# A change to a kernel

A Trainium2 kernel in Tile for eight cores. Each change is traced through the code before it is run; then its result is given, and at the end why.

## The inputs

From the reference program:

~~~python
D_MODEL = 1024
BATCH = 1
SEQ = 1024
DEPTH = 1
MEM_LEN = 256
NORM_EPS = 1e-6
GDN_HEADS = 8
GDN_DK = 128
GDN_DV = 128
GDN_CONV = 4
GDN_CHUNK = 64
DIFF_HEADS = 8
DIFF_DH = 64
DIFF_Q_BLOCK = 128
MEM_HEADS = 4
MEM_DH = 256
N_BRANCH = 3
GDN_W = GDN_HEADS * GDN_DV
GDN_QKV_W = 2 * GDN_HEADS * GDN_DK + GDN_W
DIFF_W = DIFF_HEADS * 2 * DIFF_DH
MEM_W = MEM_HEADS * MEM_DH
IN_SPLITS = (GDN_QKV_W, GDN_HEADS, GDN_HEADS, GDN_W, DIFF_W, DIFF_W, DIFF_W, DIFF_W, MEM_W, MEM_W, N_BRANCH * D_MODEL)
IN_COLS = sum(IN_SPLITS)
kernel_name = "hybrid_gdn_diffattn_memxattn_gated_merge"
_drawn_inputs = setup_float32
def setup_float32(seed: int = 0) -> dict:
    key = jax.random.key(0)
    ks = jax.random.split(key, 20)
    f32 = jnp.float32
    nrm = lambda k, shape, scale: jax.random.normal(k, shape, f32) * scale
    x = nrm(ks[0], (BATCH, SEQ, D_MODEL), 1.0)
    mem = nrm(ks[1], (BATCH, MEM_LEN, D_MODEL), 1.0)
    pre_norm_w = 1.0 + nrm(ks[2], (DEPTH, D_MODEL), 0.02)
    post_norm_w = 1.0 + nrm(ks[3], (DEPTH, D_MODEL), 0.02)
    w_in = nrm(ks[4], (DEPTH, D_MODEL, IN_COLS), D_MODEL ** -0.5)
    gdn_conv_w = nrm(ks[5], (DEPTH, GDN_CONV, GDN_QKV_W), GDN_CONV ** -0.5)
    gdn_a_log = jnp.log(jax.random.uniform(ks[6], (DEPTH, GDN_HEADS), f32, 1.0, 16.0))
    dt = jnp.exp(jax.random.uniform(ks[7], (DEPTH, GDN_HEADS), f32, math.log(1e-3), math.log(1e-1)))
    gdn_dt_bias = dt + jnp.log(-jnp.expm1(-dt))
    gdn_norm_w = 1.0 + nrm(ks[8], (DEPTH, GDN_DV), 0.02)
    diff_lambda = nrm(ks[9], (DEPTH, 4, DIFF_DH), 0.1)
    diff_norm_w = 1.0 + nrm(ks[10], (DEPTH, 2 * DIFF_DH), 0.02)
    mem_norm_w = 1.0 + nrm(ks[11], (DEPTH, D_MODEL), 0.02)
    w_mem_kv = nrm(ks[12], (DEPTH, D_MODEL, 2 * MEM_W), D_MODEL ** -0.5)
    w_br_gdn = nrm(ks[13], (DEPTH, GDN_W, D_MODEL), GDN_W ** -0.5)
    w_br_diff = nrm(ks[14], (DEPTH, DIFF_W, D_MODEL), DIFF_W ** -0.5)
    w_br_mem = nrm(ks[15], (DEPTH, MEM_W, D_MODEL), MEM_W ** -0.5)
    w_out = nrm(ks[16], (DEPTH, D_MODEL, D_MODEL), D_MODEL ** -0.5)
    return {"x": x, "mem": mem, "pre_norm_w": pre_norm_w, "post_norm_w": post_norm_w, "w_in": w_in, "gdn_conv_w": gdn_conv_w, "gdn_a_log": gdn_a_log, "gdn_dt_bias": gdn_dt_bias, "gdn_norm_w": gdn_norm_w, "diff_lambda": diff_lambda, "diff_norm_w": diff_norm_w, "mem_norm_w": mem_norm_w, "w_mem_kv": w_mem_kv, "w_br_gdn": w_br_gdn, "w_br_diff": w_br_diff, "w_br_mem": w_br_mem, "w_out": w_out}
def setup_float32(seed=0):
    import zlib
    import numpy as np
    out = dict(_drawn_inputs(seed))
    spreads = {}
    factors = {'post_norm_w': 4.244,
     'gdn_norm_w': 4.863,
     'diff_lambda': 5.746,
     'diff_norm_w': 5.578,
     'mem_norm_w': 8.0}
    for name, (base, spread) in spreads.items():
        noise = np.random.default_rng([zlib.crc32(name.encode()), seed]).standard_normal(out[name].shape)
        drawn = base * np.exp(spread * noise) if base else spread * noise
        out[name] = __import__('jax').numpy.asarray(drawn.astype(out[name].dtype))
    for name, factor in factors.items():
        out[name] = (out[name] * factor).astype(out[name].dtype)
    return out
def setup_inputs():
    return {k: jnp.asarray(v).astype(jnp.bfloat16) for k, v in setup_float32(0).items()}
~~~

## The kernel

This version passes the check below. Parts that the changes do not touch are left out, as marked.

~~~python
import math
import numpy as np
import ml_dtypes
import concourse.bass as bass
from concourse import mybir
from concourse.libnrt import (
    PhysicalAddress,
    TRN2_NUM_CORES_PER_NODE,
    get_dma_mask_from_physical,
    logical_to_physical_core_id,
)
from concourse.kernels.custom_comms.operand import DstId, remote_transfer
BF = mybir.dt.bfloat16
F32 = mybir.dt.float32
AF = mybir.ActivationFunctionType
ALU = mybir.AluOpType
AX = mybir.AxisListType.X
GROUPS = [list(range(8))]
EPS = 1e-6
def input_shard_spec():
    return {}
def _tables():
    i = np.arange(128)
    cols = [np.eye(128)]
    cols.append(np.where(i[None, :] > i[:, None], -1e30, 0.0))
    cols.append((i[:, None] > i[None, :]).astype(np.float64))
    cols.append((i[None, :] >= i[:, None]).astype(np.float64))
    for b in (2, 4, 8, 16, 32, 64):
        j, n = i[:, None], i[None, :]
        ok = (j // (2 * b) == n // (2 * b)) & (j % (2 * b) < b) & (n % (2 * b) >= b)
        cols.append(-ok.astype(np.float64))
    n, j = i[:, None], i[None, :]
    cols.append(-((j // 2 == n // 2) & (j % 2 == 0) & (n % 2 == 1)).astype(np.float64))
    cb = np.concatenate(cols, axis=1).astype(ml_dtypes.bfloat16)
    u = (i[:, None] <= i[None, :]).astype(np.float32)
# ... lines 36 to 41 left out
    bias[8, :, 0:2] = 1.0
    return cb, u, bias.astype(ml_dtypes.bfloat16)
def kernel(tc, ins, outs):
    nc = tc.nc
    V, S, G, T = nc.vector, nc.scalar, nc.gpsimd, nc.tensor
    SP = nc.sync
    x = ins["x"]
    w_in = ins["w_in"]
    out = outs[0]
    pid = nc.partition_id()
    cb_np, u_np, bias_np = _tables()
    cb_d = nc.inline_tensor(cb_np, name="cb_tab")
    u_d = nc.inline_tensor(u_np, name="u_tab")
    bias_d = nc.inline_tensor(bias_np, name="bias_tab")
    with (
        tc.sbuf_pool(name="wb", bufs=7) as wb,
        tc.sbuf_pool(name="cst", bufs=1) as cst,
        tc.sbuf_pool(name="tp", bufs=12) as tp,
        tc.sbuf_pool(name="f4", bufs=2) as f4p,
        tc.sbuf_pool(name="wk1", bufs=1) as wk1,
        tc.sbuf_pool(name="m4", bufs=2) as m4,
        tc.sbuf_pool(name="up", bufs=3) as up,
        tc.sbuf_pool(name="wk", bufs=2) as wk,
        tc.psum_pool(name="g", bufs=3) as g_pool,
        tc.psum_pool(name="pj", bufs=2) as pj_pool,
        tc.psum_pool(name="sc", bufs=1) as sc_pool,
        tc.psum_pool(name="sm", bufs=1) as sm_pool,
    ):
        def wtile(name):
            return wb.tile([128, 8, 512], BF, name=name, tag="wbig")
        def c2k(name, shape=[128, 8, 128], dt=BF):
            return cst.tile(shape, dt, name=name)
        def t2k(name):
            return tp.tile([128, 8, 128], BF, name=name, tag="t")
        def u2k(name, shape=[128, 8, 128]):
            return up.tile(shape, BF, name=name, tag="u")
        def f4(name, shape=[128, 8, 128], dt=F32):
            return f4p.tile(shape, dt, name=name, tag="f4")
        def pj(name="pjt"):
            return pj_pool.tile([128, 512], F32, name=name, tag="pj")
        def gt(name, shape=[128, 4, 128], dt=F32):
            return g_pool.tile(shape, dt, name=name, tag="g")
        def sct(name):
            return sc_pool.tile([128, 1024], F32, name=name, tag="sc")
        def smt(name, shape=[128, 8, 128]):
            return sm_pool.tile(shape, BF, name=name, tag="sm")
        def small(name, n=8, dt=F32):
            return cst.tile([128, n], dt, name=name)
        f2 = lambda t: t[:].rearrange("p a b -> p (a b)")
        flat = lambda ap: ap.rearrange("p a b -> p (a b)")
        flip = [0]
        def evac(o, i):
            flip[0] ^= 1
            if flip[0]:
                S.copy(o, i)
            else:
                V.tensor_copy(o, i)
        cb = cst.tile([128, 11, 128], BF, name="cb")
        ident, causal, strictL, upI = cb[:, 0, :], cb[:, 1, :], cb[:, 2, :], cb[:, 3, :]
        one_t = cst.tile([128, 1], BF, name="one_t")
        V.memset(one_t[:], 1.0)
        ones = one_t[:, 0:1]
        onesb = ones.to_broadcast([128, 128])
        lvl = {l: cb[:, 3 + l, :] for l in range(1, 7)}
        neg1 = cb[:, 10, :]
        xts = [wb.tile([128, 4, 1024], BF, name=f"xt{a}", tag="wbig") for a in range(2)]
        hT = cst.tile([128, 8, 1024], BF, name="hT")
        xr = x[0].rearrange("(t p) d -> p t d", p=128)
        wT3 = wb.tile([128, 3, 8, 128], BF, name="wT3", tag="wbig")
        wDK = wb.tile([128, 2, 8, 128], BF, name="wDK", tag="wbig")
        wR = wb.tile([128, 8, 384], BF, name="wR", tag="wbig")
        wTn = lambda n_: wT3[:, n_, :, :] if n_ < 3 else wDK[:, n_ - 3, :, :]
        prowA = cst.tile([8, 128], BF, name="prowA")
        prowB = cst.tile([12, 128], BF, name="prowB")
        prowC = cst.tile([10, 128], BF, name="prowC")
# ... lines 117 to 121 left out
        wab = cst.tile([128, 8, 16], BF, name="wab")
        u32 = cst.tile([128, 128], F32, name="u32")
        lamb = cst.tile([128, 2, 2, 64], BF, name="lamb")
        def load_x(a):
            SP.dma_start(xts[a // 2][:, 2 * (a % 2) : 2 * (a % 2) + 2, :], xr[:, 2 * a : 2 * a + 2, :])
        def load_w(dst, base, mult, width, eng=SP):
            eng.dma_start(
                dst,
                w_in[0, :, bass.ds(pid * mult + base, width)].rearrange("(k p) c -> p k c", p=128),
            )
        load_x(0)
        SP.dma_start(cb[:, 0, :], cb_d[:, 0:128])
        SP.dma_start(prowA[:], ins["pre_norm_w"][0].rearrange("(k p) -> k p", p=128))
        load_x(1)
        load_w(wTn(1), 1024, 128, 128)
        load_x(2)
        load_x(3)
        for n_ in range(3):
            SP.dma_start(
                prowB[4 * n_ : 4 * n_ + 4, :], ins["gdn_conv_w"][0, :, bass.ds(pid * 128 + 1024 * n_, 128)]
            )
        load_w(wTn(0), 0, 128, 128)
        load_w(wTn(2), 2048, 128, 128)
        SP.dma_start(wab[:], w_in[0, :, 3072:3088].rearrange("(k p) c -> p k c", p=128))
        SP.dma_start(adb[:, 0:1], ins["gdn_a_log"][0, bass.ds(pid, 1)].partition_broadcast(128))
        SP.dma_start(adb[:, 1:2], ins["gdn_dt_bias"][0, bass.ds(pid, 1)].partition_broadcast(128))
        SP.dma_start(u32[:], u_d[:, :])
        SP.dma_start(cb[:, 1:11, :], cb_d[:, 128:1408].rearrange("p (a b) -> p a b", b=128))
        load_w(wTn(3), 4112, 128, 128)
        load_w(wTn(4), 5136, 128, 128)
        load_w(wR[:, :, 0:128], 3088, 128, 128)
        load_w(wR[:, :, 128:256], 7184, 128, 128)
        load_w(wR[:, :, 256:384], 6160, 128, 128)
        SP.dma_start(prowC[0:8, :], ins["mem_norm_w"][0].rearrange("(k p) -> k p", p=128))
        SP.dma_start(prowC[8:9, :], ins["gdn_norm_w"][0].unsqueeze(0))
        SP.dma_start(prowC[9:10, :], ins["diff_norm_w"][0].unsqueeze(0))
        SP.dma_start(lamb[:], ins["diff_lambda"][0].rearrange("(a b) d -> a b d", a=2).partition_broadcast(128))
        kA = c2k("kA")
        qA = c2k("qA")
        kB = c2k("kB")
        qB = c2k("qB")
        bsl = bias_d[bass.ds(pid, 1), 0, :, :].rearrange("a r s -> (a r) s")
        SP.dma_start(f2(kA)[64:128, :], bsl)
        SP.dma_start(f2(kB)[0:64, :], bsl)
        SP.dma_start(f2(qA)[64:128, :], bias_d[8, 1, :, :])
        SP.dma_start(f2(qB)[0:64, :], bias_d[8, 1, :, :])
        memt = m4.tile([128, 2, 1024], BF, name="memt", tag="m4")
        SP.dma_start(memt[:], ins["mem"][0].rearrange("(t p) d -> p t d", p=128))
        hid = pid // 2
        par = pid % 2
        wkv = wtile("wkv")
        wkvd = ins["w_mem_kv"][0].rearrange("(k p) c -> p k c", p=128)
        SP.dma_start(wkv[:, :, 0:256], wkvd[:, :, bass.ds(hid * 256, 256)])
        SP.dma_start(wkv[:, :, 256:512], wkvd[:, :, bass.ds(hid * 256 + 1024, 256)])
        wmq = wtile("wmq")
        wir = w_in[0].rearrange("(k p) c -> p k c", p=128)
        SP.dma_start(wmq[:, :, 0:256], wir[:, :, bass.ds(hid * 256 + 8208, 256)])
        SP.dma_start(wmq[:, :, 256:512], wir[:, :, bass.ds(hid * 256 + 9232, 256)])
        mhalf = small("mhalf", 8)
        V.memset(mhalf[:], -0.5)
        def rsqrt(dst, src, n):
            G.tensor_tensor(dst, src, mhalf[:, 0:n], ALU.pow)
        rcv = {key: c2k(f"rcv_{key}") for key in ("gdn", "diff", "mem")}
        oT_gdn = c2k("oT_gdn")
        y = c2k("y")
        fo = c2k("fo")
        oT_diff = c2k("oT_diff")
        Zt = {1: rcv["gdn"], 2: oT_gdn, 3: y, 4: fo, 5: oT_diff}
        def columns(dst, rows, n):
            pt = smt("ptc", [128, 128])
            T.transpose(pt[:, 0:n], rows[:], ident[0:n, 0:n])
            V.tensor_copy(dst[:], pt[:, 0:n])
# ... lines 194 to 197 left out
        Rb = cst.tile([128, 1024], BF, name="Rb")
        pre = []
        for n_ in range(3):
            p_ = tp.tile([128, 1028], BF, name=f"pre{n_}", tag="t")
            V.memset(p_[:, 0:4], 0.0)
            pre.append(p_)
        def rows(pr):
            return xts[pr // 2][:, 2 * (pr % 2) : 2 * (pr % 2) + 2, :]
        def square(pr, st):
            if st:
                junk = wk.tile([128, 1024], BF, name="junkd", tag="pd")
            else:
                junk = wk1.tile([128, 1024], BF, name="junk", tag="junk")
            xv = rows(pr)[:, st, :]
            c = 2 * pr + st
            if st:
                V.scalar_tensor_tensor(junk[:], xv, 1.0, xv, ALU.mult, ALU.mult, accum_out=ss[:, c : c + 1])
            else:
                S.activation(junk[:], xv, AF.Square, accum_out=ss[:, c : c + 1])
        def turn(pr):
            pts = []
            for kh in range(2):
                pt = gt("pt", [128, 4, 256], BF)
                for kk_ in range(4):
                    k = 4 * kh + kk_
                    for st in range(2):
                        T.transpose(
                            pt[:, kk_, st * 128 : st * 128 + 128], rows(pr)[:, st, k * 128 : (k + 1) * 128], ident
                        )
                pts.append(pt)
            return pts
        def turned(pr, pts):
            cols = slice(pr * 256, pr * 256 + 256)
            V.tensor_tensor(
                hT[:, 0:4, cols], pts[0][:], prew[:, 0:4].unsqueeze(2).to_broadcast([128, 4, 256]), ALU.mult
            )
            for kk_ in range(4):
                S.activation(hT[:, 4 + kk_, cols], pts[1][:, kk_, :], AF.Copy, scale=prew[:, 4 + kk_ : 5 + kk_])
        def rstd(hf):
            sl = slice(4 * hf, 4 * hf + 4)
            V.tensor_scalar(m2[:, sl], ss[:, sl], 1.0 / 1024, EPS, ALU.mult, ALU.add)
            rsqrt(rs[:, sl], m2[:, sl], 4)
        def spread(hf):
            dg = wk.tile([128, 4, 128], BF, name="dg", tag="dg")
            for st in range(4):
                V.tensor_scalar(dg[:, st, :], ident, rs[:, 4 * hf + st : 4 * hf + st + 1], None, ALU.mult)
            rp = sct("rp")
            T.matmul(rp[:, 0:512], onesb, flat(dg[:]), start=True, stop=True)
            S.copy(Rb[:, hf * 512 : hf * 512 + 512], rp[:, 0:512])
        def project(n_, half, ps, ks):
            for k in ks:
                T.matmul(ps[:], wTn(n_)[:, k, :], hT[:, k, half * 512 : half * 512 + 512], start=k == 0, stop=k == 7)
        def projected(n_, half, ps):
            V.tensor_tensor(
                pre[n_][:, 4 + half * 512 : 4 + half * 512 + 512], ps[:], Rb[:, half * 512 : half * 512 + 512], ALU.mult
            )
        s2k = t2k("s2k")
# ... lines 255 to 260 left out
        A = t2k("A")
        X = t2k("X")
        XT = t2k("XT")
# ... lines 264 to 267 left out
        def silu2(dst, ps):
            th = wk.tile([128, 512], BF, name="cth", tag="cth")
            S.activation(th[:], ps, AF.Tanh, scale=0.5)
            V.scalar_tensor_tensor(dst, th[:], 1.0, ps, ALU.add, ALU.mult)
        def conv_rows(n_, hf, dst):
            cps = gt("cps")
            for c in range(4):
                o = 1 + (4 * hf + c) * 128
                for t in range(4):
                    T.matmul(cps[:, c, :], pre[n_][:, o + t : o + t + 128], diag[:, 4 * n_ + t, :], start=t == 0, stop=t == 3)
            silu2(flat(dst[:, 4 * hf : 4 * hf + 4, :]), flat(cps[:]))
        bc4 = lambda ap: ap.unsqueeze(2).to_broadcast([128, 4, 128])
        halves = [(hf, slice(4 * hf, 4 * hf + 4)) for hf in range(2)]
        def norm_k(hf):
            cs = slice(4 * hf, 4 * hf + 4)
            V.tensor_tensor(sq[:, cs, :], s2k[:, cs, :], s2k[:, cs, :], ALU.mult)
            V.tensor_reduce(ssq[:, cs], sq[:, cs, :], AX, ALU.add)
            V.tensor_scalar(rr[:, cs], ssq[:, cs], 4 * EPS, None, ALU.add)
            rsqrt(rr[:, cs], rr[:, cs], 4)
        def scaled_k(hf):
            for c in range(4 * hf, 4 * hf + 4):
                V.tensor_scalar(kn[:, c, :], s2k[:, c, :], rr[:, c : c + 1], None, ALU.mult)
        EG = t2k("EG")
# ... lines 291 to 294 left out
        E = t2k("E")
        EL = t2k("EL")
        EU = t2k("EU")
        def spread_g(hf):
            Gb = gt("Gb")
            for c in range(4):
                T.matmul(Gb[:, c, :], g[:, 4 * hf + c : 4 * hf + c + 1].to_broadcast([128, 128]), u32[:], start=True, stop=True)
            return Gb
        def decay(hf, Gb):
            cs = slice(4 * hf, 4 * hf + 4)
            V.tensor_tensor(aD[:, cs, :], Gb[:], Gc[:, cs].unsqueeze(2).to_broadcast([128, 4, 128]), ALU.subtract)
            V.tensor_tensor(kdl[:, cs], Gb[:, :, 127], Gc[:, cs], ALU.subtract)
            S.activation(EG[:, cs, :], Gb[:], AF.Exp)
            S.activation(gl[:, cs], Gb[:, :, 127], AF.Exp)
            V.scalar_tensor_tensor(flat(aD[:, cs, :]), flat(aD[:, cs, :]), -1.0, flat(aD[:, cs, :]), ALU.mult, ALU.max)
            S.activation(E[:, cs, :], aD[:, cs, :], AF.Exp, scale=-1.0)
            G.tensor_tensor(EL[:, cs, :], E[:, cs, :], strictL.unsqueeze(1).to_broadcast([128, 4, 128]), ALU.mult)
        def turn_k(hf, cs):
            pt = gt("pt2", [128, 4, 128], BF)
            for c in range(4):
                T.transpose(pt[:, c, :], kn[:, 4 * hf + c, :], ident)
            S.copy(kT[:, cs, :], pt[:])
        def pair_k(hf, cs):
            kk = gt("kk")
            for c in range(4):
                T.matmul(kk[:, c, :], kT[:, 4 * hf + c, :], kT[:, 4 * hf + c, :], start=True, stop=True)
            for c in range(4):
                ci = 4 * hf + c
                V.scalar_tensor_tensor(A[:, ci, :], kk[:, c, :], beta[:, ci : ci + 1], EL[:, ci, :], ALU.mult, ALU.mult)
            V.tensor_tensor(X[:, cs, :], A[:, cs, :], neg1.unsqueeze(1).to_broadcast([128, 4, 128]), ALU.mult)
            V.tensor_tensor(X[:, cs, :], X[:, cs, :], ident.unsqueeze(1).to_broadcast([128, 4, 128]), ALU.add)
        def turn_x(hf, cs):
            pt = gt("pt3", [128, 4, 128], BF)
            for c in range(4):
                T.transpose(pt[:, c, :], X[:, 4 * hf + c, :], ident)
            return S.copy(XT[:, cs, :], pt[:])
        ET = mybir.EngineType
# ... lines 332 to 369 left out
        diag = cst.tile([128, 12, 128], BF, name="diag")
        for n_ in (1, 0, 2):
# ... lines 372 to 379 left out
        ab = cst.tile([128, 8, 2], F32, name="ab")
        am, aab, ex, thb, ln = small("am"), small("aab"), small("ex"), small("thb"), small("ln")
        sp, g, beta, bq = small("sp"), small("g"), small("beta"), small("bq")
        eal, Gc, eG, be = small("eal", 1), small("Gc"), small("eG"), small("be")
# ... lines 384 to 441 left out
        def scale_k(hf):
            cs = slice(4 * hf, 4 * hf + 4)
            G.tensor_tensor(vbk[:, cs, 128:256], kn[:, cs, :], bc4(be[:, cs]), ALU.mult)
            G.tensor_tensor(kd[:, cs, :], kn[:, cs, :], bc4(kds[:, cs]), ALU.mult)
            G.tensor_tensor(dgl[:, cs, :], ident.unsqueeze(1).to_broadcast([128, 4, 128]), bc4(gl[:, cs]), ALU.mult)
        def do_v(hf):
            cs = slice(4 * hf, 4 * hf + 4)
            conv_rows(2, hf, s2v)
            G.tensor_tensor(vbk[:, cs, 0:128], s2v[:, cs, :], bc4(bq[:, cs]), ALU.mult)
        def do_q(hf):
            cs = slice(4 * hf, 4 * hf + 4)
            ps = gt("qps")
            for t in range(4):
                T.matmul(flat(ps[:]), diag[:, t, :], pre[0][:, 1 + hf * 512 + t : 1 + hf * 512 + t + 512], start=t == 0, stop=t == 3)
            silu2(flat(qT[:, cs, :]), flat(ps[:]))
            G.tensor_tensor(sqq[:, cs, :], qT[:, cs, :], qT[:, cs, :], ALU.mult)
            G.tensor_tensor(qdT[:, cs, :], qT[:, cs, :], EG[:, cs, :], ALU.mult)
        def do_aq(hf):
            cs = slice(4 * hf, 4 * hf + 4)
            kq = gt("kq")
            for c in range(4):
                T.matmul(kq[:, c, :], kT[:, 4 * hf + c, :], qT[:, 4 * hf + c, :], start=True, stop=True)
            V.tensor_tensor(AqT[:, cs, :], kq[:], EU[:, cs, :], ALU.mult)
            qn2 = gt("qn2")
            for c in range(4):
                T.matmul(qn2[:, 0, c : c + 1], sqq[:, 4 * hf + c, :], ones, start=True, stop=True)
            V.tensor_scalar(wq[:, cs], qn2[:, 0, 0:4], 128.0 * EPS, 4.0 * EPS * 128.0 * EPS, ALU.mult, ALU.add)
        with tc.issue_after(pool_mark.ins):
            scale_k(0)
            scale_k(1)
        between = {1: (do_v, 0), 2: (do_v, 1), 3: (do_q, 0), 4: (do_q, 1), 5: (do_aq, 0), 6: (do_aq, 1)}
        def colsel(ap, b, part):
            return ap.rearrange("p (m t b) -> p m t b", t=2, b=b)[:, :, part, :]
        def colsel4(ap, b, part):
            return ap.rearrange("p c (m t b) -> p c m t b", t=2, b=b)[:, :, :, part, :]
        for l in range(1, 7):
            b = 2**l
            m = 64 // b
            packed = lambda ap: ap.rearrange("p c (m b) -> p c m b", b=b)
            packed1 = lambda ap: ap.rearrange("p (m b) -> p m b", b=b)
            msk = colsel(lvl[l], b, 1).unsqueeze(1).to_broadcast([128, 4, m, b])
            Z = Zt[l] if l < 6 else t2k("Z6")
            for hf, cs in halves:
# ... lines 485 to 505 left out
        MT = t2k("MT")
        PT = t2k("PT")
# ... lines 508 to 514 left out
        for hf in range(2):
            cs = slice(4 * hf, 4 * hf + 4)
            mp = gt("mp")
            for c in range(4):
# ... lines 519 to 530 left out
        def step(c):
            ps = gt("sps")
            T.matmul(ps[:, 0, :], kd[:, c, :], uw[:, c, 0:128], start=True, stop=False)
            T.matmul(ps[:, 0, :], MT[:, c, :], St[:, c, :], start=False, stop=True)
            V.tensor_copy(St[:, c + 1, :], ps[:, 0, :])
        N = TRN2_NUM_CORES_PER_NODE
        phys = [[logical_to_physical_core_id(lg, nd, trn_type="TRN2") for lg in range(N)] for nd in range(4)]
        def a2a(src, name):
            dst = rcv[name]
            with tc.collective(replica_groups=GROUPS, shared_outs=[dst[:]], sems=1, stream=name) as cc:
                (recv,) = cc.sems
                for arm in tc.SwitchCoreId([mybir.EngineType.Pool], n=4 * N):
                    lg = arm.logical
                    me = lg % 8
                    table = phys[arm.node_id_4]
                    peers = []
                    for r in range(8):
                        to = table[lg - me + r]
                        mask = get_dma_mask_from_physical(int(arm) % N, to)
                        peers.append((bin(mask).count("1"), r, to, mask))
                    taken = 0
                    transfers = []
                    for _, r, to, mask in sorted(peers):
                        free = [e for e in range(16) if (mask & ~taken) >> e & 1][:2]
                        assert len(free) == 2
                        mine = sum(1 << e for e in free)
                        taken |= mine
                        pa = PhysicalAddress.from_phys(to)
                        transfers.append(
                            remote_transfer(
                                dst_ids=[DstId(rid=pa.rid, pnc=pa.pnc)],
                                dma_engine_mask=mine,
                                remote_sem=recv.sem,
                                src=src[:, r, :],
                                dst=dst[:, me, :],
                            )
                        )
                    cc.remote_dma_fused(transfers)
                cc.wait_inc(recv, 16, acquire=[dst[:]])
        for n_, (da, db, sc_) in ((3, (qA, qB, 0.125)), (4, (kA, kB, 1.0))):
            for half in range(2):
                ps = pj()
                for k in range(8):
                    T.matmul(ps[:], wTn(n_)[:, k, :], hT[:, k, half * 512 : half * 512 + 512], start=k == 0, stop=k == 7)
                hs_ = slice(half * 512, half * 512 + 512)
                V.scalar_tensor_tensor(f2(da)[0:64, hs_], ps[0:64, :], sc_, Rb[0:64, hs_], ALU.mult, ALU.mult)
                V.scalar_tensor_tensor(f2(db)[64:128, hs_], ps[64:128, :], sc_, Rb[64:128, hs_], ALU.mult, ALU.mult)
        zz = cst.tile([128, 8, 256], BF, name="zz")
        zs, dzs = zz[:, :, 0:128], zz[:, :, 128:256]
        vd = c2k("vd")
        for st2 in range(2):
            ps = pj()
            for s4 in range(4):
                st = 4 * st2 + s4
                for k in range(8):
                    T.matmul(ps[:, s4 * 128 : s4 * 128 + 128], hT[:, k, st * 128 : (st + 1) * 128], wR[:, k, 256:384], start=k == 0, stop=k == 7)
            for s4 in range(4):
                st = 4 * st2 + s4
                S.mul(vd[:, st, :], ps[:, s4 * 128 : s4 * 128 + 128], rs[:, st : st + 1])
        hsel = cst.tile([128, 8, 512], BF, name="hsel")
        with tc.high_priority(offset=-4000):
            with tc.issue_after(pool_mark.ins):
                for k in range(8):
                    G.tensor_tensor(
                        hsel[:, k, :].rearrange("p (r j) -> p r j", r=8),
                        hT[:, k, :].rearrange("p (r j) -> p r j", r=8)[:, :, bass.ds(par * 64, 64)],
                        Rb[:].rearrange("p (r j) -> p r j", r=8)[:, :, bass.ds(par * 64, 64)],
                        ALU.mult,
                    )
            ms = small("ms", 2)
            dgm = wk.tile([128, 4, 128], BF, name="dgm", tag="dg")
            for st in range(2):
                junk = wk1.tile([128, 1024], BF, name="junk", tag="junk")
                with tc.issue_after(act_mark.ins):
                    S.activation(junk[:], memt[:, st, :], AF.Square, accum_out=ms[:, st : st + 1])
            V.tensor_scalar(ms[:], ms[:], 1.0 / 1024, EPS, ALU.mult, ALU.add)
# ... lines 607 to 609 left out
            mT = m4.tile([128, 8, 256], BF, name="mT", tag="m4")
            for k2 in range(4):
                pt = pj("ptm")
                for kk_ in range(2):
                    k = 2 * k2 + kk_
                    for st in range(2):
                        T.matmul(pt[:, kk_ * 256 + st * 128 : kk_ * 256 + st * 128 + 128], memt[:, st, k * 128 : (k + 1) * 128], dgm[:, st, :], start=True, stop=True)
                for kk_ in range(2):
                    k = 2 * k2 + kk_
                    S.activation(mT[:, k, :], pt[:, kk_ * 256 : kk_ * 256 + 256], AF.Copy, scale=mnw[:, k : k + 1])
            mkT = cst.tile([128, 2, 256], BF, name="mkT")
            mv = cst.tile([128, 2, 256], BF, name="mv")
            for d in range(2):
                ps = pj()
                for k in range(8):
                    T.matmul(ps[:, 0:256], wkv[:, k, d * 128 : d * 128 + 128], mT[:, k, :], start=k == 0, stop=k == 7)
                S.copy(mkT[:, d, :], ps[:, 0:256])
                ps = pj()
                for k in range(8):
                    T.matmul(ps[:, 0:256], mT[:, k, d * 128 : d * 128 + 128], wkv[:, k, 256:512], start=k == 0, stop=k == 7)
                S.copy(mv[:, d, :], ps[:, 0:256])
            mqT = u2k("mqT", [128, 2, 512])
            mzs = u2k("mzs", [128, 2, 512])
            for d in range(4):
                ps = pj()
                for k in range(8):
                    T.matmul(ps[:], wmq[:, k, d * 128 : d * 128 + 128], hsel[:, k, :], start=k == 0, stop=k == 7)
                if d < 2:
                    S.mul(mqT[:, d, :], ps[:], 1.0 / 16)
                else:
                    th = wk.tile([128, 512], BF, name="mth", tag="mth")
                    S.activation(th[:], ps[:], AF.Tanh, scale=0.5)
                    V.scalar_tensor_tensor(mzs[:, d - 2, :], th[:], 1.0, ps[:], ALU.add, ALU.mult)
        hown = c2k("hown")
        def wload(src, name):
            r = []
            for hh in range(2):
                t = wtile(f"{name}{hh}")
                SP.dma_start(t[:], src[:, :, hh * 512 : hh * 512 + 512])
                r.append(t)
            return r
        wg = [wload(wir[:, :, 10256 + 1024 * b : 10256 + 1024 * (b + 1)], f"wg{b}") for b in range(3)]
        wbr = {
            key: wload(ins[f"w_br_{key}"][0].rearrange("(k p) c -> p k c", p=128), f"wbr_{key}")
            for key in ("mem", "gdn", "diff")
        }
        wo = wload(ins["w_out"][0].rearrange("(k p) c -> p k c", p=128), "wo")
        pw = cst.tile([128, 1024], BF, name="pw")
        SP.dma_start(pw[:], ins["post_norm_w"][0].partition_broadcast(128))
        lp = cst.tile([128, 2, 64], F32, name="lp")
        V.tensor_tensor(lp[:], lamb[:, :, 0, :], lamb[:, :, 1, :], ALU.mult)
        ls = small("ls", 2)
        V.tensor_reduce(ls[:], lp[:], AX, ALU.add)
        le = small("le", 2)
        S.activation(le[:], ls[:], AF.Exp)
        nlam = small("nlam", 1)
        V.tensor_tensor(nlam[:], le[:, 1:2], le[:, 0:1], ALU.subtract)
        lam_init = 0.8 - 0.6 * math.exp(-0.3 * 0)
        V.tensor_scalar(nlam[:], nlam[:], -lam_init, None, ALU.add)
        od = c2k("od")
        sums = cst.tile([128, 2, 8], F32, name="sums")
        hd = small("hd")
        for i in range(8):
            nk = (i + 1) * 128
            mx = wk.tile([128, 2], F32, name="mx", tag="mx")
            ps_ = []
            def scores(dst, qq, kk_):
                for c0 in range(0, nk, 512):
                    c1 = min(nk, c0 + 512)
                    last = c1 == nk
                    T.matmul(dst[:, c0:c1], qq[:, i, :], f2(kk_)[:, c0:c1], start=True, stop=not last)
                    if last:
                        T.matmul(dst[:, nk - 128 : nk], ident, causal, start=False, stop=True)
            if i < 4:
                sc = sct("sc")
                scores(sc[:, 0:512], qA, kA)
                scores(sc[:, 512:1024], qB, kB)
                V.tensor_reduce(mx[:], sc[:].rearrange("p (m n) -> p m n", m=2)[:, :, 0:nk], AX, ALU.max, negate=True)
            for m, (qq, kk_) in enumerate(((qA, kA), (qB, kB))):
# ... lines 689 to 695 left out
                p_ = wk.tile([128, 1024], BF, name=f"p{m}", tag=f"p{m}")
                S.activation(p_[:, 0:nk], scv, AF.Exp, bias=mx[:, m : m + 1], accum_out=sums[:, m, i : i + 1])
                ps_.append(p_)
            cf = wk.tile([128, 1], F32, name="cf", tag="cf")
            rc = wk.tile([128, 1], F32, name="rc", tag="rc")
            V.reciprocal(rc[:], sums[:, 1, i : i + 1])
            V.tensor_scalar(cf[:], rc[:], sums[:, 0, i : i + 1], nlam[:, 0:1], ALU.mult, ALU.mult)
            pd = wk.tile([128, 1024], BF, name="pd", tag="pd")
            V.scalar_tensor_tensor(pd[:, 0:nk], ps_[1][:, 0:nk], cf[:, 0:1], ps_[0][:, 0:nk], ALU.mult, ALU.add)
            pt = smt("pt5")
            for kb in range(i + 1):
                T.transpose(pt[:, kb, :], pd[:, kb * 128 : (kb + 1) * 128], ident)
            pT = wk.tile([128, 8, 128], BF, name="pT", tag="pT")
            S.copy(pT[:, 0 : i + 1, :], pt[:, 0 : i + 1, :])
            po = sm_pool.tile([128, 512], F32, name="po", tag="sm")
            for kb in range(i + 1):
                T.matmul(po[:, 0:128], pT[:, kb, :], vd[:, kb, :], start=kb == 0, stop=kb == i)
            S.copy(od[:, i, :], po[:, 0:128])
            sqd = wk.tile([128, 128], BF, name="sqd", tag="jo")
            V.scalar_tensor_tensor(sqd[:], od[:, i, :], 1.0, od[:, i, :], ALU.mult, ALU.mult, accum_out=hd[:, i : i + 1])
        for st2 in range(4):
            ps = pj()
            for s4 in range(2):
                st = 2 * st2 + s4
                for k in range(8):
                    T.matmul(ps[:, s4 * 256 : s4 * 256 + 256], hT[:, k, st * 128 : (st + 1) * 128], wR[:, k, 0:256], start=k == 0, stop=k == 7)
            th = wk.tile([128, 512], BF, name="th", tag="cth")
            for s4 in range(2):
                st = 2 * st2 + s4
                S.activation(th[:, s4 * 256 : s4 * 256 + 256], ps[:, s4 * 256 : s4 * 256 + 256], AF.Tanh, scale=rs5[:, st : st + 1])
            V.scalar_tensor_tensor(flat(zz[:, 2 * st2 : 2 * st2 + 2, :]), th[:], 1.0, ps[:], ALU.add, ALU.mult)
        def mem_scores():
            pmT = u2k("pmT", [128, 2, 512])
            mx = small("mxm", 4)
            sm4 = small("smm", 4)
            pm = tp.tile([128, 4, 256], BF, name="pm", tag="t")
            for s2 in range(2):
                sc3 = gt("scm", [128, 2, 256])
                for s1 in range(2):
                    st = 2 * s2 + s1
                    for d in range(2):
                        T.matmul(sc3[:, s1, :], mqT[:, d, st * 128 : st * 128 + 128], mkT[:, d, :], start=d == 0, stop=d == 1)
                V.tensor_reduce(mx[:, 2 * s2 : 2 * s2 + 2], sc3[:], AX, ALU.max, negate=True)
                for s1 in range(2):
                    st = 2 * s2 + s1
                    S.activation(pm[:, st, :], sc3[:, s1, :], AF.Exp, bias=mx[:, st : st + 1], accum_out=sm4[:, st : st + 1])
                V.reciprocal(sm4[:, 2 * s2 : 2 * s2 + 2], sm4[:, 2 * s2 : 2 * s2 + 2])
                for s1 in range(2):
                    st = 2 * s2 + s1
                    V.tensor_scalar(pm[:, st, :], pm[:, st, :], sm4[:, st : st + 1], 0.5, ALU.mult, ALU.mult)
            for s2 in range(2):
                pt = gt("pt7", [128, 2, 256], BF)
                for s1 in range(2):
                    st = 2 * s2 + s1
                    for d in range(2):
                        T.transpose(pt[:, d, s1 * 128 : s1 * 128 + 128], pm[:, st, d * 128 : d * 128 + 128], ident)
                S.copy(pmT[:, :, s2 * 256 : s2 * 256 + 256], pt[:])
            return pmT
        oTm = c2k("oTm")
        def mem_out(pmT):
            for d in range(2):
                ps = gt("pv")
                for mb in range(2):
                    T.matmul(flat(ps[:]), mv[:, mb, d * 128 : d * 128 + 128], pmT[:, mb, :], start=mb == 0, stop=mb == 1)
                V.tensor_tensor(
                    oTm[:, :, d * 64 : d * 64 + 64],
                    flat(ps[:]).rearrange("p (r j) -> p r j", r=8),
                    mzs[:, d, :].rearrange("p (r j) -> p r j", r=8),
                    ALU.mult,
                )
        mem_out(mem_scores())
        a2a(oTm, "mem")
        hs = small("hs")
        on = t2k("on")
        for hf, cs in halves:
# ... lines 771 to 773 left out
            for c in range(4):
# ... lines 775 to 777 left out
                junk = wk.tile([128, 128], BF, name="jo", tag="jo")
                S.activation(junk[:], ops[:, c, :], AF.Square, scale=128.0**-0.5, accum_out=hs[:, ci : ci + 1])
            V.tensor_tensor(hs[:, cs], hs[:, cs], wq[:, cs], ALU.add)
            V.tensor_tensor(hs[:, cs], hs[:, cs], m2[:, cs], ALU.mult)
            rsqrt(hs[:, cs], hs[:, cs], 4)
            for c in range(4):
                ci = 4 * hf + c
                V.scalar_tensor_tensor(on[:, ci, :], ops[:, c, :], hs[:, ci : ci + 1], zs[:, ci, :], ALU.mult, ALU.mult)
        for hf, cs in halves:
            pt = gt("pt4", [128, 4, 128], BF)
            for c in range(4):
                T.transpose(pt[:, c, :], on[:, 4 * hf + c, :], ident)
            V.tensor_scalar(oT_gdn[:, cs, :], pt[:], gnw, 0.5, ALU.mult, ALU.mult)
        a2a(oT_gdn, "gdn")
        V.tensor_tensor(
            hown[:],
            hT[:, :, bass.ds(pid * 128, 128)],
            Rb[:, bass.ds(pid * 128, 128)].unsqueeze(1).to_broadcast([128, 8, 128]),
            ALU.mult,
        )
        thg = cst.tile([128, 3, 8, 128], BF, name="thg")
        def gates(b):
            for q4 in range(2):
                ps = pj()
                for dd in range(4):
                    d = q4 * 4 + dd
                    for k in range(8):
                        T.matmul(
                            ps[:, dd * 128 : dd * 128 + 128],
                            wg[b][d // 4][:, k, dd * 128 : dd * 128 + 128],
                            hown[:, k, :],
                            start=k == 0,
                            stop=k == 7,
                        )
                S.activation(
                    thg[:, b, q4 * 4 : q4 * 4 + 4, :],
                    ps[:].rearrange("p (a b) -> p a b", a=4),
                    AF.Tanh,
                    scale=0.5,
                )
        gates(0)
        s0sq = small("s0sq")
        ond = wk.tile([128, 8, 128], BF, name="ond", tag="pd")
        for lo, hi in ((0, 6), (6, 8)):
            cc_ = slice(lo, hi)
            V.tensor_tensor(s0sq[:, cc_], sums[:, 0, cc_], sums[:, 0, cc_], ALU.mult)
            V.tensor_scalar(s0sq[:, cc_], s0sq[:, cc_], EPS, None, ALU.mult)
            V.scalar_tensor_tensor(hd[:, cc_], hd[:, cc_], 1.0 / 128, s0sq[:, cc_], ALU.mult, ALU.add)
            V.tensor_tensor(hd[:, cc_], hd[:, cc_], m2[:, cc_], ALU.mult)
            rsqrt(hd[:, cc_], hd[:, cc_], hi - lo)
            for c in range(lo, hi):
                V.scalar_tensor_tensor(ond[:, c, :], od[:, c, :], hd[:, c : c + 1], dzs[:, c, :], ALU.mult, ALU.mult)
            pt = gt("pt4d", [128, hi - lo, 128], BF)
            for c in range(lo, hi):
                T.transpose(pt[:, c - lo, :], ond[:, c, :], ident)
            V.tensor_scalar(oT_diff[:, cc_, :], pt[:], dnw, 0.5 * (1.0 - lam_init), ALU.mult, ALU.mult)
        a2a(oT_diff, "diff")
        SP.dma_start(f2(fo), x[0, bass.ds(pid * 128, 128), :])
        gates(1)
        gates(2)
        for n_, (key, gi) in enumerate((("mem", 2), ("gdn", 0), ("diff", 1))):
            for q4 in range(2):
                ps = pj()
                for dd in range(4):
                    d = q4 * 4 + dd
                    for k in range(8):
                        if key == "mem":
                            rhs = rcv[key][:, (k // 2) * 2 : (k // 2) * 2 + 2, (k % 2) * 64 : (k % 2) * 64 + 64]
                        else:
                            rhs = rcv[key][:, k, :]
                        T.matmul(
                            ps[:, dd * 128 : dd * 128 + 128],
                            wbr[key][d // 4][:, k, dd * 128 : dd * 128 + 128],
                            rhs,
                            start=k == 0,
                            stop=k == 7,
                        )
                qs = slice(q4 * 4, q4 * 4 + 4)
                if n_ == 0:
                    V.scalar_tensor_tensor(flat(y[:, qs, :]), flat(thg[:, gi, qs, :]), 1.0, ps[:], ALU.add, ALU.mult)
                else:
                    tmp = wk.tile([128, 512], BF, name="ytmp", tag="mth")
                    V.scalar_tensor_tensor(tmp[:], flat(thg[:, gi, qs, :]), 1.0, ps[:], ALU.add, ALU.mult)
                    V.tensor_tensor(flat(y[:, qs, :]), flat(y[:, qs, :]), tmp[:], ALU.add)
        fs = small("fs", 4)
        fin = m4.tile([128, 1024], F32, name="fin", tag="m4")
        fof = f2(fo)
        pofs = [gt("po_out"), gt("po_out2")]
        for half in range(2):
            hsl = slice(half * 512, half * 512 + 512)
            for d in range(8):
                T.matmul(flat(pofs[half][:]), y[:, d, :], wo[half][:, d, :], start=d == 0, stop=d == 7)
            junk = wk1.tile([128, 1024], BF, name="junk", tag="junk")
            S.activation(junk[:, 0:512], flat(pofs[half][:]), AF.Square, accum_out=fs[:, half : half + 1])
            V.tensor_tensor(fin[:, hsl], flat(pofs[half][:]), pw[:, hsl], ALU.mult)
            if half == 0:
                V.tensor_scalar(fs[:, 0:1], fs[:, 0:1], 1.0 / 1024, 4 * EPS, ALU.mult, ALU.add)
        V.tensor_scalar(fs[:, 2:3], fs[:, 1:2], 1.0 / 1024, fs[:, 0:1], ALU.mult, ALU.add)
        rsqrt(fs[:, 3:4], fs[:, 2:3], 1)
        for half in range(2):
            hsl = slice(half * 512, half * 512 + 512)
            V.scalar_tensor_tensor(fof[:, hsl], fin[:, hsl], fs[:, 3:4], fof[:, hsl], ALU.mult, ALU.add)
        with tc.collective(replica_groups=GROUPS, shared_outs=[hT[:]], sems=2) as cc:
            for arm in tc.SwitchCoreId([mybir.EngineType.Pool], n=4 * N):
                lg = arm.logical
                table = phys[arm.node_id_4]
                dst = table[lg - lg % 8]
                to = PhysicalAddress.from_phys(dst)
                for half in range(2):
                    cc.remote_dma(
                        hT[:, lg % 8, half * 512 : half * 512 + 512],
                        fof[:, half * 512 : half * 512 + 512],
                        remote_sem=cc.sems[half],
                        pid=to.pnc,
                        routing_id=to.rid,
                        dma_engine_mask=get_dma_mask_from_physical(int(arm) % 128, dst),
                    )
                if lg % 8 == 0:
                    total = sum(bin(get_dma_mask_from_physical(table[lg + r], dst)).count("1") for r in range(8))
                    for half in range(2):
                        cc.wait_inc(cc.sems[half], total, acquire=[hT[:, :, half * 512 : half * 512 + 512]])
        outr = out[0].rearrange("(r p) f -> p r f", p=128)
        SP.dma_start(outr[:, :, 0:512], hT[:, :, 0:512])
        S.dma_start(outr[:, :, 512:1024], hT[:, :, 512:1024])
~~~

## The check

Each version is built for the chip and then run in the instruction-level simulator with its race detector on. The run must end, and the outputs must be finite and agree with the reference within bounds. A version can fail by a data race, a semaphore race, a deadlock, NaN or inf, wrong values, a read of memory that it has not written, or a refusal by the build. The simulator fills memory that was never written with NaN and refuses most reads of bytes that still belong to an earlier tile. Tile gives a tile its slot at its first write; tiles of one tag take their slots in the order in which the code first writes them, while other ready work may be reordered; a deadlock over slots is found when the kernel is built.

## Change 1, to the kernel above

~~~diff
--- before.py
+++ after.py
@@ -54,7 +54,7 @@
     u_d = nc.inline_tensor(u_np, name="u_tab")
     bias_d = nc.inline_tensor(bias_np, name="bias_tab")
     with (
-        tc.sbuf_pool(name="wb", bufs=7) as wb,
+        tc.sbuf_pool(name="wb", bufs=8) as wb,
         tc.sbuf_pool(name="cst", bufs=1) as cst,
         tc.sbuf_pool(name="tp", bufs=12) as tp,
         tc.sbuf_pool(name="f4", bufs=2) as f4p,
@@ -177,6 +177,7 @@
         wir = w_in[0].rearrange("(k p) c -> p k c", p=128)
         SP.dma_start(wmq[:, :, 0:256], wir[:, :, bass.ds(hid * 256 + 8208, 256)])
         SP.dma_start(wmq[:, :, 256:512], wir[:, :, bass.ds(hid * 256 + 9232, 256)])
+        hsel = wtile("hsel")
         mhalf = small("mhalf", 8)
         V.memset(mhalf[:], -0.5)
         def rsqrt(dst, src, n):
@@ -567,18 +568,18 @@
                         )
                     cc.remote_dma_fused(transfers)
                 cc.wait_inc(recv, 16, acquire=[dst[:]])
-        for n_, (da, db, sc_) in ((3, (qA, qB, 0.125)), (4, (kA, kB, 1.0))):
-            for half in range(2):
-                ps = pj()
-                for k in range(8):
-                    T.matmul(ps[:], wTn(n_)[:, k, :], hT[:, k, half * 512 : half * 512 + 512], start=k == 0, stop=k == 7)
-                hs_ = slice(half * 512, half * 512 + 512)
-                V.scalar_tensor_tensor(f2(da)[0:64, hs_], ps[0:64, :], sc_, Rb[0:64, hs_], ALU.mult, ALU.mult)
-                V.scalar_tensor_tensor(f2(db)[64:128, hs_], ps[64:128, :], sc_, Rb[64:128, hs_], ALU.mult, ALU.mult)
+        def qk(n_, half):
+            da, db, sc_ = ((qA, qB, 0.125), (kA, kB, 1.0))[n_ - 3]
+            ps = pj()
+            for k in range(8):
+                T.matmul(ps[:], wTn(n_)[:, k, :], hT[:, k, half * 512 : half * 512 + 512], start=k == 0, stop=k == 7)
+            hs_ = slice(half * 512, half * 512 + 512)
+            V.scalar_tensor_tensor(f2(da)[0:64, hs_], ps[0:64, :], sc_, Rb[0:64, hs_], ALU.mult, ALU.mult)
+            V.scalar_tensor_tensor(f2(db)[64:128, hs_], ps[64:128, :], sc_, Rb[64:128, hs_], ALU.mult, ALU.mult)
         zz = cst.tile([128, 8, 256], BF, name="zz")
         zs, dzs = zz[:, :, 0:128], zz[:, :, 128:256]
         vd = c2k("vd")
-        for st2 in range(2):
+        def dv(st2):
             ps = pj()
             for s4 in range(4):
                 st = 4 * st2 + s4
@@ -587,7 +588,51 @@
             for s4 in range(4):
                 st = 4 * st2 + s4
                 S.mul(vd[:, st, :], ps[:, s4 * 128 : s4 * 128 + 128], rs[:, st : st + 1])
-        hsel = cst.tile([128, 8, 512], BF, name="hsel")
+        hown = c2k("hown")
+        V.tensor_tensor(
+            hown[:],
+            hT[:, :, bass.ds(pid * 128, 128)],
+            Rb[:, bass.ds(pid * 128, 128)].unsqueeze(1).to_broadcast([128, 8, 128]),
+            ALU.mult,
+        )
+        def wload(src, name):
+            r = []
+            for hh in range(2):
+                t = wtile(f"{name}{hh}")
+                SP.dma_start(t[:], src[:, :, hh * 512 : hh * 512 + 512])
+                r.append(t)
+            return r
+        wg = [wload(wir[:, :, 10256 + 1024 * b : 10256 + 1024 * (b + 1)], f"wg{b}") for b in range(3)]
+        wbr = {
+            key: wload(ins[f"w_br_{key}"][0].rearrange("(k p) c -> p k c", p=128), f"wbr_{key}")
+            for key in ("mem", "gdn", "diff")
+        }
+        wo = wload(ins["w_out"][0].rearrange("(k p) c -> p k c", p=128), "wo")
+        pw = cst.tile([128, 1024], BF, name="pw")
+        SP.dma_start(pw[:], ins["post_norm_w"][0].partition_broadcast(128))
+        thg = cst.tile([128, 3, 8, 128], BF, name="thg")
+        def gate(b, q4):
+            ps = pj()
+            for dd in range(4):
+                for k in range(8):
+                    T.matmul(
+                        ps[:, dd * 128 : dd * 128 + 128],
+                        wg[b][q4][:, k, dd * 128 : dd * 128 + 128],
+                        hown[:, k, :],
+                        start=k == 0,
+                        stop=k == 7,
+                    )
+            S.activation(
+                thg[:, b, q4 * 4 : q4 * 4 + 4, :], ps[:].rearrange("p (a b) -> p a b", a=4), AF.Tanh, scale=0.5
+            )
+        qk(3, 0)
+        dv(0)
+        qk(3, 1)
+        dv(1)
+        qk(4, 0)
+        gate(0, 0)
+        qk(4, 1)
+        gate(0, 1)
         with tc.high_priority(offset=-4000):
             with tc.issue_after(pool_mark.ins):
                 for k in range(8):
@@ -640,22 +685,6 @@
                     th = wk.tile([128, 512], BF, name="mth", tag="mth")
                     S.activation(th[:], ps[:], AF.Tanh, scale=0.5)
                     V.scalar_tensor_tensor(mzs[:, d - 2, :], th[:], 1.0, ps[:], ALU.add, ALU.mult)
-        hown = c2k("hown")
-        def wload(src, name):
-            r = []
-            for hh in range(2):
-                t = wtile(f"{name}{hh}")
-                SP.dma_start(t[:], src[:, :, hh * 512 : hh * 512 + 512])
-                r.append(t)
-            return r
-        wg = [wload(wir[:, :, 10256 + 1024 * b : 10256 + 1024 * (b + 1)], f"wg{b}") for b in range(3)]
-        wbr = {
-            key: wload(ins[f"w_br_{key}"][0].rearrange("(k p) c -> p k c", p=128), f"wbr_{key}")
-            for key in ("mem", "gdn", "diff")
-        }
-        wo = wload(ins["w_out"][0].rearrange("(k p) c -> p k c", p=128), "wo")
-        pw = cst.tile([128, 1024], BF, name="pw")
-        SP.dma_start(pw[:], ins["post_norm_w"][0].partition_broadcast(128))
         lp = cst.tile([128, 2, 64], F32, name="lp")
         V.tensor_tensor(lp[:], lamb[:, :, 0, :], lamb[:, :, 1, :], ALU.mult)
         ls = small("ls", 2)
@@ -713,7 +742,7 @@
             S.copy(od[:, i, :], po[:, 0:128])
             sqd = wk.tile([128, 128], BF, name="sqd", tag="jo")
             V.scalar_tensor_tensor(sqd[:], od[:, i, :], 1.0, od[:, i, :], ALU.mult, ALU.mult, accum_out=hd[:, i : i + 1])
-        for st2 in range(4):
+        def zdz(st2):
             ps = pj()
             for s4 in range(2):
                 st = 2 * st2 + s4
@@ -724,6 +753,10 @@
                 st = 2 * st2 + s4
                 S.activation(th[:, s4 * 256 : s4 * 256 + 256], ps[:, s4 * 256 : s4 * 256 + 256], AF.Tanh, scale=rs5[:, st : st + 1])
             V.scalar_tensor_tensor(flat(zz[:, 2 * st2 : 2 * st2 + 2, :]), th[:], 1.0, ps[:], ALU.add, ALU.mult)
+        for st2 in range(4):
+            zdz(st2)
+            if st2 < 2:
+                gate(1, st2)
         def mem_scores():
             pmT = u2k("pmT", [128, 2, 512])
             mx = small("mxm", 4)
@@ -789,33 +822,6 @@
                 T.transpose(pt[:, c, :], on[:, 4 * hf + c, :], ident)
             V.tensor_scalar(oT_gdn[:, cs, :], pt[:], gnw, 0.5, ALU.mult, ALU.mult)
         a2a(oT_gdn, "gdn")
-        V.tensor_tensor(
-            hown[:],
-            hT[:, :, bass.ds(pid * 128, 128)],
-            Rb[:, bass.ds(pid * 128, 128)].unsqueeze(1).to_broadcast([128, 8, 128]),
-            ALU.mult,
-        )
-        thg = cst.tile([128, 3, 8, 128], BF, name="thg")
-        def gates(b):
-            for q4 in range(2):
-                ps = pj()
-                for dd in range(4):
-                    d = q4 * 4 + dd
-                    for k in range(8):
-                        T.matmul(
-                            ps[:, dd * 128 : dd * 128 + 128],
-                            wg[b][d // 4][:, k, dd * 128 : dd * 128 + 128],
-                            hown[:, k, :],
-                            start=k == 0,
-                            stop=k == 7,
-                        )
-                S.activation(
-                    thg[:, b, q4 * 4 : q4 * 4 + 4, :],
-                    ps[:].rearrange("p (a b) -> p a b", a=4),
-                    AF.Tanh,
-                    scale=0.5,
-                )
-        gates(0)
         s0sq = small("s0sq")
         ond = wk.tile([128, 8, 128], BF, name="ond", tag="pd")
         for lo, hi in ((0, 6), (6, 8)):
@@ -833,8 +839,8 @@
             V.tensor_scalar(oT_diff[:, cc_, :], pt[:], dnw, 0.5 * (1.0 - lam_init), ALU.mult, ALU.mult)
         a2a(oT_diff, "diff")
         SP.dma_start(f2(fo), x[0, bass.ds(pid * 128, 128), :])
-        gates(1)
-        gates(2)
+        gate(2, 0)
+        gate(2, 1)
         for n_, (key, gi) in enumerate((("mem", 2), ("gdn", 0), ("diff", 1))):
             for q4 in range(2):
                 ps = pj()
~~~

### Trace

1. The diff, hunk by hunk.
   - Pool `wb`: `bufs=7` becomes `bufs=8`; tag `wbig`, 8192 bytes per partition per slot.
   - `hsel = wtile("hsel")` after the `wmq` loads: `hsel` moves to tag `wbig`.
   - The q/k loop becomes `qk(n_, half)`; PSUM tag `pj`, writes `qA qB kA kB`.
   - The v loop becomes `dv(st2)`; `pj`, writes `vd`.
   - The `cst` allocation of `hsel` goes. `hown`, `wload`, `wg`, `wbr`, `wo`, `pw`, `thg` and a new `gate(b, q4)` move above the memory block, followed by interleaved calls of `qk`, `dv` and `gate(0, ·)`.
   - The old `hown`/`wload` block after the memory block goes.
   - The z loop becomes `zdz`, with `gate(1, st2)` for `st2` 0 and 1.
   - The old `hown` product, `thg` and `gates(0)` go; `gates(1)` and `gates(2)` become `gate(2, 0)` and `gate(2, 1)`.

2. Space. One more `wbig` slot adds 8*512*2 = 8192 bytes per partition. The removed `cst` tile `[128, 8, 512]` in BF returns 8192 bytes. Net growth is 0, so no sum is needed.

3. `qk` and `dv`. `((qA, qB, 0.125), (kA, kB, 1.0))[n_ - 3]` gives the q triple for 3 and the k triple for 4. Calls are (3,0), (3,1), (4,0), (4,1), so all four halves are written as before. `dv(0)` and `dv(1)` cover `st` 0 to 7. All run before the attention loop that reads `qA`, `kA` and `vd`.

4. `gate`. With q4 = 0 the old index `wg[b][d // 4]` had d = 0..3, so `wg[b][0]`; with q4 = 1, d = 4..7 gave `wg[b][1]`. The new `wg[b][q4]` agrees, and the column slice `dd * 128` is unchanged. Each `ps` is [128, 512] F32 = 2048 bytes, one bank. The four dd groups use disjoint columns, and each finishes its eight k before the next starts with `start=k == 0`, so no open sum loses its bits. The calls (0,0), (0,1), (1,0), (1,1), (2,0), (2,1) fill all of `thg` before the branch loop reads it.

5. `hown`. Does it read finished data? It reads `hT` and `Rb`, written by `turned` and `spread`; the same `hT` feeds the matmuls in `qk`, and `Rb` its multiplies. Tile tracks those writes. The operation is a Vector multiply over SBUF, legal with step 1 along the row. First reader is `gate(0, 0)`, after the writing line. That closes it.

6. Tag `wbig` now. A tile takes its slot at its first write, and tiles of one tag are first written in code order. Where is `hsel` first written? The line `hsel = wtile("hsel")` writes nothing. The only printed write is `G.tensor_tensor(hsel[:, k, :]...` inside the memory block, which follows the `wload` calls in the new code. The left-out lines above the product are unchanged by the diff; in the old code `hsel` was bound only after them, so no executed line there can write it.

7. The sequence of first writes, in code order:
   - 1 `xt0`, 2 `wT3`, 3 `xt1`, 4 `wDK`, 5 `wR`, 6 `wkv`, 7 `wmq`: seven slots.
   - 8 `wg00`: the eighth slot.
   - 9 `wg01`, 10 `wg10`, 11 `wg11`, 12 `wg20`, 13 `wg21`.
   - 14, 15 `wbr_mem`; 16, 17 `wbr_gdn`; 18, 19 `wbr_diff`; 20, 21 `wo`.
   - 22 `hsel`.

   In the old code `hsel` was outside the tag, so the sequence ended at 21.

8. Question: can 14 of the first 21 tiles be released before `hsel` is written? With 8 slots, tile 22 needs at least 22 - 8 = 14 releases. Going through the readers:
   - `xt0`, `xt1`, `wT3`, `wDK` are read by the projections and `qk`; none of these needs `hsel`.
   - `wkv` is read by the `mkT` and `mv` matmuls, which need `mT`, not `hsel`.
   - `wmq` is read by `T.matmul(ps[:], wmq[:, k, d * 128 : ...], hsel[:, k, :]`. It cannot be released before `hsel` exists.
   - `wR` is read by `dv` and by `zdz`; `zdz` takes `ps = pj()` after the four `pj` tiles of the `wmq` loop.
   - `wg00`, `wg01` are read by `gate(0, ·)`, early enough.
   - `wg10` to `wg21` are read by `gate(1, ·)` and `gate(2, ·)`, whose `pj` tiles also come after those of the `wmq` loop.
   - `wbr_mem` is read against `rcv["mem"]`, filled by `a2a(oTm, "mem")`. `oTm` needs `pmT` from `mqT`, and `mqT` comes from the `hsel` matmuls.
   - `wbr_gdn`, `wbr_diff` and `wo` are read later still, and `wo` needs `y`, which starts with the mem branch.

9. Count. Granting even `wR` and every `wg` tile an early release gives `xt0 xt1 wT3 wDK wR wkv` = 6 plus six `wg` = 12. That is below 14. The two missing releases would have to come from `wmq`, the branch weights or `wo`. `wmq` and `wbr_mem` need `hsel` directly. `wbr_gdn` and `wbr_diff` are read by matmuls into `pj` tiles that follow the mem branch's in code order, so they wait for `hsel` as well. `wo` needs `y`.

10. The stricter count uses the `pj` order. The `wmq` loop's first `pj` tile is written by a matmul that reads `hsel`, so the later `pj` tiles of `zdz` and `gate(1, ·)` have their first write behind it. Releases without `hsel` are then `xt0 xt1 wT3 wDK wkv wg00 wg01` = 7, half of the 14.

11. Could `with tc.high_priority(offset=-4000):` lift the `hsel` writes ahead of the weight loads? Priority lets ready work move, but the first writes of one tag keep code order. Tile 22 may not take a slot before tiles 9 to 21 have theirs, and `hsel` has the loaders of those tiles before it. The priority line does not open the cycle.

12. The cycle in full: `hsel` waits for a slot behind tiles up to `wo1`; those wait for releases of `wmq`, `wR` and the later `wg` and `wbr` tiles; `wmq` is released only by matmuls that read `hsel`. No semaphore or engine order outside it breaks it. It is a cycle over slots, which the build finds.

13. Remaining places. `zdz(st2)` with `gate(1, st2)` uses `wg[1][0]` and `wg[1][1]`, both legal shapes. The final collective into `hT` follows all readers, and `hown` now reads `hT` earlier, which only helps. The moved `pw` load is read only at the end. No other fault appears.

14. Forecast. The values and operands trace clean, so the only fault is the placement of `hsel` in `wbig`, and it holds on every schedule. The tile call stands beside the eighth slot, but that slot goes to `wg00`, the next tile written. The build should report a deadlock over slots before any simulated instruction runs. The residual chance of passing rests on the priority line admitting `hsel` out of code order.

Verdict before the run: it deadlocks (chance of passing: 6 in 100).

### Result

The version deadlocked.

~~~text
concourse.bass_interp.DeadlockException: Deadlock detected!
Tile wbr_gdn0_1102 (needed by I-1103, InstDMACopy from kernel.py::602) is waiting for a slot of tag 'wbig' of pool 'wb' (bufs=8); all of that tag's slots are held by wR_145, wbr_mem0_1098, wbr_mem1_1100, wg10_1090, wg11_1092, wg20_1094, wg21_1096, wmq_196.
If the tiles on a line above must be live at the same time, raise bufs= for their tag or give some of them another tag.
Core 0, ins I-1105, InstDMACopy from kernel.py::602 deadlocked waiting for instruction I-1103, InstDMACopy from kernel.py::602 to start in instruction I-1105
Core 0, ins I-1107, InstDMACopy from kernel.py::602 deadlocked waiting for instruction I-1105, InstDMACopy from kernel.py::602 to start in instruction I-1107
Core 0, ins I-1303, InstTensorTensor from kernel.py::639 deadlocked waiting for instruction I-1113, InstDMACopy from kernel.py::602 to start in instruction I-1303
Core 0, ins I-1304, InstTensorTensor from kernel.py::639 deadlocked waiting for instruction I-1113, InstDMACopy from kernel.py::602 to start in instruction I-1304
Core 0, ins I-1307, InstTensorTensor from kernel.py::639 deadlocked waiting for instruction I-1113, InstDMAC
~~~

## Trying a fix

Step 10 found this. `wbr_gdn0`, tile 16, needs eight releases; its seven are those missing from the eight holders listed. I-1303, the `hsel` product, waits for I-1113, a later load. The cut message changes nothing. `hsel` must be written before `wg00`; its inputs are ready there.

~~~diff
--- before.py
+++ after.py
@@ -589,4 +589,13 @@
                 st = 4 * st2 + s4
                 S.mul(vd[:, st, :], ps[:, s4 * 128 : s4 * 128 + 128], rs[:, st : st + 1])
+        with tc.high_priority(offset=-4000):
+            with tc.issue_after(pool_mark.ins):
+                for k in range(8):
+                    G.tensor_tensor(
+                        hsel[:, k, :].rearrange("p (r j) -> p r j", r=8),
+                        hT[:, k, :].rearrange("p (r j) -> p r j", r=8)[:, :, bass.ds(par * 64, 64)],
+                        Rb[:].rearrange("p (r j) -> p r j", r=8)[:, :, bass.ds(par * 64, 64)],
+                        ALU.mult,
+                    )
         hown = c2k("hown")
         V.tensor_tensor(
@@ -635,12 +644,4 @@
         gate(0, 1)
         with tc.high_priority(offset=-4000):
-            with tc.issue_after(pool_mark.ins):
-                for k in range(8):
-                    G.tensor_tensor(
-                        hsel[:, k, :].rearrange("p (r j) -> p r j", r=8),
-                        hT[:, k, :].rearrange("p (r j) -> p r j", r=8)[:, :, bass.ds(par * 64, 64)],
-                        Rb[:].rearrange("p (r j) -> p r j", r=8)[:, :, bass.ds(par * 64, 64)],
-                        ALU.mult,
-                    )
             ms = small("ms", 2)
             dgm = wk.tile([128, 4, 128], BF, name="dgm", tag="dg")
~~~

`hsel` becomes tile 8 and takes the free slot. `wg00` to `wg11` then need at most four releases, met by `xt0`, `xt1`, `wT3` and `wDK`. With `hsel`, `wmq`, `wkv`, `wR` and the early `wg` tiles gone, twelve releases precede `gate(2, 0)`, enough for `wbr_diff1`; `wg20` and `wg21` supply the last two for `wo`. Space and operands do not change. The risk is an ordering in a left-out line or a second fault hidden behind the deadlock. Chance of passing: 88 in 100.

The patched version passed the check.

The run confirms that with the product moved up, the cycle over slots is gone; the patched version was not run on a chip. The patch cures the fault and keeps the whole change. It gives up letting `wg00` and later loads take their slots before `hsel`. "must be written before `wg00`" is too strong: as tile 10, after `wg01`, `hsel` would need two releases, which `xt0` and `xt1` supply.

## Why change 1 failed

The rule stated under the check decides the case: a tile gets its slot at its first write, and tiles of one tag are first written in code order. The line `hsel = wtile("hsel")` writes nothing, so it reserves no slot ahead of the loads that now stand above the product. In the starting kernel `hsel` was a `cst` tile, outside the tag, and that protected these lines.

On a chip. The build stops while the instructions are being ordered, so no program exists and nothing reaches a chip.

The trace in hindsight. The forecast was right. Steps 6 to 8 decided it: the first write, the count to 22, and `wmq` waiting on `hsel`. Two details are wrong and change no count: step 8 has `xt0` and `xt1` read by the projections and `qk`, but their readers are `square` and `turn`, which do not need `hsel` either; step 9 says that `wbr_mem` needs `hsel` directly, but it does so through `mqT` and `oTm`, as step 8 has it. Step 10's seven releases are what the message implies. The result bears out step 11 and settles the doubt left in step 14: the priority line did not let `hsel` take a slot out of code order. The patched version keeps that priority line and passes once the product stands above the loads. Step 6 reasoned past left-out lines, and the results do not contradict it.

To carry over. When a tile moves into a shared slot tag, find its first write rather than its `tile()` call, number the tag's first writes in code order, and check that no earlier tile's release that the moved tile has to wait for depends on the moved one.
